# A change to a kernel

A Trainium2 kernel in Tile. Each change is traced through the code before it is run; then its result is given, and at the end why.

## The inputs

From the reference program:

~~~python
D_MODEL = 1024
BATCH = 1
SEQ = 256
DEPTH = 2
GRID_W = 64
CTX_LEN = 256
H_A = 4
DK_A = 128
DV_A = 128
CONV_K = 5
GDN_CHUNK = 64
HQ_B = 8
HKV_B = 2
GROUP_B = HQ_B // HKV_B
DH_B = 64
WINDOW = 128
WIN_BLOCK = 128
ROPE_BASE = 10000.0
H_C = 4
DK_C = 128
DV_C = 128
HGRN_CHUNK = 64
N_GROUPS = 4
EXPERTS_PER_GROUP = 8
N_EXPERTS = N_GROUPS * EXPERTS_PER_GROUP
TOP_K_IN_GROUP = 2
D_EXPERT = 512
MOE_BLOCK = 128
N_BRANCH = 3
DEEPNORM_ALPHA = (2 * DEPTH) ** 0.25
DEEPNORM_BETA = (8 * DEPTH) ** -0.25
LN_EPS = 1e-5
RMS_EPS = 1e-6
L2_EPS = 1e-6
MASK_VALUE = -1e30
F_FLOOR = 1e-30
A_QKV = 2 * H_A * DK_A + H_A * DV_A
IN_SIZES = (A_QKV, 2 * H_A, 2 * H_A, H_A * DV_A,
            HQ_B * DH_B, HKV_B * DH_B, HKV_B * DH_B,
            H_C * DK_C, 2 * H_C * DK_C, H_C * DV_C, H_C * DV_C,
            N_BRANCH * D_MODEL)
D_IN = sum(IN_SIZES)
IN_SPLIT_POINTS = tuple(int(v) for v in np.cumsum(IN_SIZES)[:-1])
F32 = jnp.float32
~~~

The reference program's inputs, by name, type and shape:

~~~text
x: float32 [1, 256, 1024]
c: float32 [1, 1024]
ctx: float32 [1, 256, 1024]
c_ctx: float32 [1024]
w_mod: float32 [2, 1024, 6144]
b_mod: float32 [2, 6144]
w_in: float32 [2, 1024, 8464]
conv_a: float32 [2, 5, 1536]
gdn_a_log: float32 [2, 2, 4]
gdn_dt_bias: float32 [2, 2, 4]
gdn_norm_w: float32 [2, 128]
attn_sink: float32 [2, 8]
hgrn_lb_logits: float32 [2, 2, 512]
hgrn_norm_w: float32 [2, 128]
w_branch_a: float32 [2, 512, 1024]
w_branch_b: float32 [2, 512, 1024]
w_branch_c: float32 [2, 512, 1024]
w_out: float32 [2, 1024, 1024]
ln1_g: float32 [2, 1024]
ln1_b: float32 [2, 1024]
ln2_g: float32 [2, 1024]
ln2_b: float32 [2, 1024]
w_group: float32 [2, 1024, 4]
b_group: float32 [2, 4]
w_router: float32 [2, 1024, 32]
b_router: float32 [2, 32]
w1: float32 [2, 32, 1024, 512]
w3: float32 [2, 32, 1024, 512]
w2: float32 [2, 32, 512, 1024]
~~~

## The kernel

This version passes the check below. Parts that the changes do not touch are left out, as marked.

~~~python
import math
from contextlib import ExitStack
import numpy as np
import concourse.bass as bass
import concourse.tile as tile
from concourse import mybir
from concourse.bass import ds
from concourse._compat import with_exitstack
F32 = mybir.dt.float32
F32R = mybir.dt.float32r
BF16 = mybir.dt.bfloat16
I32 = mybir.dt.int32
AF = mybir.ActivationFunctionType
OP = mybir.AluOpType
AX = mybir.AxisListType
PSUM = bass.MemoryType.PSUM
DRAM = bass.MemoryType.DRAM
P = 128
D = 1024
KD = D // P
T = 512
NB = T // P
CTX = 256
NLAYER = 2
NH = 4
HID = 512
NE = 32
NG = 4
EPG = 8
QKV = 1536
DIN = 8464
C_BETA = 1536
C_GA = 1552
C_BQ, C_BK, C_BV = 2064, 2576, 2704
C_CQ, C_CF, C_CI, C_CG = 2832, 3344, 4368, 4880
C_MG = 5392
ALPHA = (2 * NLAYER) ** 0.25
LN_EPS, RMS_EPS, L2_EPS = 1e-5, 1e-6, 1e-6
ORDER = ((0, 1, 2, 3), (1, 0, 3, 2))
LEVELS = (64, 32, 16, 8, 4, 2, 1)
RB = 64
N_CST = 5
CST_NAMES = ("ident", "ui", "li", "us", "ls")
# ... lines 44 to 48 left out
    lv = [(p // (2 * hb) == f // (2 * hb)) & (p // hb != f // hb) for hb in LEVELS[3:]] + [p == f]
# ... lines 50 to 63 left out
def backbone(ctx: ExitStack, tc: tile.TileContext, a, out, dbg=None, upto=None):
    nc = tc.nc
    dbg = dbg or {}
    def dump(name, src):
        if name in dbg:
            nc.sync.dma_start(dbg[name], src)
    const = ctx.enter_context(tc.tile_pool(name="const", bufs=1))
    wpool = ctx.enter_context(tc.tile_pool(name="wpool", bufs=4))
    dram = ctx.enter_context(tc.tile_pool(name="dscr", bufs=1, space=DRAM))
    psum = ctx.enter_context(tc.tile_pool(name="psum", bufs=1, space=PSUM))
    def ps_tile(shape, tag="mx", name="ps"):
        return psum.tile(shape, F32, tag=tag, name=name, bufs={"pj": 3, "mx": 4, "md": 1}[tag])
    mm = nc.tensor.matmul
    Q = [slice(32 * q, 32 * q + 32) for q in range(4)]
    cst = const.tile([P, N_CST, P], F32, name="cst")
    nc.sync.dma_start(cst, a["cst"])
    ident, ui, li, us, ls = [cst[:, i] for i in range(N_CST)]
    ones = const.tile([P, P], F32, name="ones")
    nc.vector.memset(ones, 1.0)
    X = const.tile([P, NB, D], F32, name="X")
    def transpose(o, i):
        nc.tensor.transpose(o, i, ident[:i.shape[0], :i.shape[0]])
    def rsqrt(pool, y, x, n, tag):
        t = pool.tile([P, n], F32, name="rq_t", tag="sm", bufs=6)
        h = pool.tile([P, n], F32, name="rq_h", tag="sm", bufs=6)
        nc.vector.tensor_scalar(y.bitcast(I32), x.bitcast(I32), 1, None, op0=OP.arith_shift_right)
        nc.vector.tensor_scalar(y.bitcast(I32), y.bitcast(I32), -1.0, float(0x5f3759df), op0=OP.mult, op1=OP.add)
        nc.vector.tensor_scalar(h, x, -0.5, None, op0=OP.mult)
        for _ in range(3):
            nc.vector.tensor_mul(t, y, y)
            nc.vector.tensor_mul(t, t, h)
            nc.vector.scalar_tensor_tensor(y, t, 1.5, y, op0=OP.add, op1=OP.mult)
    def bcast_rows(dst, src_row):
        nc.sync.dma_start(dst, src_row.partition_broadcast(P))
    def load_row(pool, name, src):
        t = pool.tile([P, D], F32, name=name)
        bcast_rows(t, src)
        return t
    def wtile(name="w"):
        return wpool.tile([P, 2048], F32, tag="hl", name=name)
    def rtile(name="raw"):
        return wpool.tile([P, 1024], F32, tag="raw", name=name)
    BOTH = (nc.gpsimd, nc.vector)
# ... lines 107 to 122 left out
    def col_load(src, c0, cn):
        return (lambda dst: nc.sync.dma_start(dst, src[:, c0:c0 + cn].rearrange("(k p) c -> p k c", p=P))), cn
    def cols_unit(src, c0, n, kt=KD, engines=(nc.gpsimd,)):
        w = 128
        return split_unit(kt, [[col_load(src, c, min(w, c0 + n - c))] for c in range(c0, c0 + n, w)], engines)
    work = []
    state = {"unit": None}
    def enqueue(name, prepare, computes):
        u = {"name": name, "prepare": prepare, "w": None}
        for i, f in enumerate(computes):
            work.append((u, i == 0, f))
    def prepared(u):
        if u["w"] is None:
            u["w"] = u["prepare"]()
        return u["w"]
    def fill(n=1):
        for _ in range(min(n, len(work))):
            u, first, f = work.pop(0)
            w = prepared(u)
            if first:
                nxt = next((x for x, _, _ in work if x is not u), None)
                if nxt is not None:
                    prepared(nxt)
            f(w)
            bg(2)
    def need(*names):
        while any(u["name"] in names for u, _, _ in work):
            fill()
    def mm3(ps, st, mv, kt):
        for k in range(kt):
            mm(ps, st[0](k), mv[0](k), start=(k == 0), stop=False)
            mm(ps, st[0](k), mv[1](k), start=False, stop=False)
            mm(ps, st[1](k), mv[0](k), start=False, stop=(k == kt - 1))
    modT = [const.tile([P, 6, 2, KD], F32, name=f"modT{i}") for i in range(NLAYER)]
    bmT = [const.tile([P, 6, KD], F32, name=f"bmT{i}") for i in range(NLAYER)]
    mod_d = [{v: dram.tile([2, D], F32, name=f"mod_d{i}_{v}") for v in (2, 5)} for i in range(NLAYER)]
    sT = const.tile([P, KD, 32], F32, name="sT")
    lnT = const.tile([P, 4, NLAYER, KD], F32, name="lnT")
    def mod_prepare():
        with tc.tile_pool(name="modp", bufs=1) as pool:
            r = pool.tile([4 * NLAYER * KD, P], F32, name="lnr")
# ... lines 164 to 168 left out
            r = pool.tile([16, P], F32, name="cr")
            nc.sync.dma_start(r[0:8], a["c_ctx"].rearrange("(k p) -> k p", p=P))
            nc.sync.dma_start(r[8:16], a["c"].rearrange("b (k p) -> (b k) p", p=P))
            th = pool.tile([16, P], F32, name="cth")
# ... lines 173 to 179 left out
            for i in range(NLAYER):
                b = pool.tile([6 * KD, P], F32, name="bm", tag="bm")
# ... lines 182 to 187 left out
    def mod_steps(l, v, ahead=0):
        hold = {}
        def load(k):
            if k < KD and k not in hold:
                hold[k] = rtile("wmod")
                nc.sync.dma_start(hold[k], a["w_mod"][l, k * P:(k + 1) * P, v * D:(v + 1) * D])
# ... lines 194 to 210 left out
        def finish():
            row = modp.tile([P, 256], F32, name="row", tag="row")
# ... lines 213 to 225 left out
    modp = ctx.enter_context(tc.tile_pool(name="modrow", bufs=1))
    background = []
    def bg(n):
        for _ in range(min(n, len(background))):
            background.pop(0)()
    def mod_rows(pool, l, v, streams):
        t = {s: pool.tile([P, D], F32, name=f"mrow{v}_{s}") for s in streams}
        for s in streams:
            bcast_rows(t[s], mod_d[l][v][s])
        return t
    lbD = dram.tile([2, 2, HID], F32, name="lbD")
    def lower_bounds(pool):
        lg = pool.tile([2, 3, HID], F32, name="lg")
        nc.sync.dma_start(lg[:, 0:2], a["hgrn_lb_logits"])
        nc.vector.tensor_max(lg[:, 2], lg[:, 0], lg[:, 1])
        for i in range(2):
            nc.vector.tensor_sub(lg[:, i], lg[:, i], lg[:, 2])
            nc.scalar.activation(lg[:, i], lg[:, i], AF.Exp)
        nc.vector.tensor_add(lg[:, 2], lg[:, 0], lg[:, 1])
        nc.vector.reciprocal(lg[:, 2], lg[:, 2])
        nc.vector.tensor_mul(lg[:, 0], lg[:, 1], lg[:, 2])
        nc.vector.tensor_scalar(lg[:, 1], lg[:, 0], -1.0, 1.0, op0=OP.mult, op1=OP.add)
        nc.scalar.dma_start(lbD.rearrange("x d h -> d x h"), lg[:, 0:2])
    def scale_shift(l, vsh, norm=None):
        sc, sh = modT[l][:, vsh + 1], modT[l][:, vsh]
        if norm is None:
            return sc, sh
        nl, i = norm
        t = const.tile([P, 2, 2, KD], F32, name=f"ss{l}_{vsh}")
        full = [P, 2, KD]
        nc.gpsimd.tensor_mul(t[:, 0], sc, lnT[:, i, nl][:, None, :].to_broadcast(full))
        nc.gpsimd.tensor_mul(t[:, 1], sc, lnT[:, i + 1, nl][:, None, :].to_broadcast(full))
        nc.gpsimd.tensor_add(t[:, 1], t[:, 1], sh)
        return t[:, 0], t[:, 1]
    def x_T(b0, nb, k):
        ps = ps_tile([P, 512])
        for b in range(nb):
            transpose(ps[:, b * P:(b + 1) * P], X[:, b0 + b, k * P:(k + 1) * P])
        return ps[:, :nb * P]
    def normalise(bs):
        n = len(bs)
        mv = const.tile([P, n, 2], F32, name="bmv", tag="bmv", bufs=2)
        ve, r = [const.tile([P, n], F32, name="bve", tag="bve", bufs=4) for _ in range(2)]
        for i, b in enumerate(bs):
            st = const.tile([P, 2, 6], F32, name="bst", tag="bst", bufs=2)
# ... lines 271 to 275 left out
        nm = const.tile([P, n], F32, name="bnm", tag="bve", bufs=4)
# ... lines 277 to 279 left out
    def affine(eng, b, g_row, b_row):
        eng.tensor_mul(X[:, b], X[:, b], g_row)
        eng.tensor_add(X[:, b], X[:, b], b_row)
# ... lines 283 to 290 left out
    for l in range(NLAYER):
        need_ctx = l < NLAYER - 1
        q0 = 0 if need_ctx else CTX
        blocks = range(q0 // P, NB)
        nq = T - q0
        yD = [dram.tile([HID, T], F32, name=f"yD{l}_{i}") for i in range(3)]
        gD = dram.tile([HID, T], F32, name=f"gaD{l}")
        cgD = dram.tile([HID, T], F32, name=f"gcD{l}")
        bD = dram.tile([768, T], F32, name=f"bD{l}")
        cqD = dram.tile([HID, T], F32, name=f"cqD{l}")
        cfD = dram.tile([T, 1024], F32, name=f"cfD{l}")
        ciD = dram.tile([T, HID], F32, name=f"ciD{l}")
        mgD = dram.tile([3 * D, T], F32, name=f"mgD{l}")
        aD = [[dram.tile([P, NH * P], F32, name=f"aD{l}_{d}_{c}") for c in range(NB)] for d in range(2)]
        proj = ExitStack()
        hpool = proj.enter_context(tc.tile_pool(name=f"hT{l}", bufs=1))
        stage = proj.enter_context(tc.tile_pool(name=f"stage{l}", bufs=3))
        hTr = hpool.tile([P, 2, KD, T], F32R, name="hT")
        ssc, ssh = scale_shift(l, 0, (l - 1, 2) if l else None)
        for s in range(2):
            for k in range(KD):
                tk = slice(s * CTX, s * CTX + CTX)
                ps = x_T(2 * s, 2, k)
                ht = stage.tile([P, CTX], F32, name="ht", tag="st")
# ... lines 315 to 318 left out
        def proj_T(unit, off, n, t0, ps):
            hr, lr = unit
            mm3(ps, (lambda k: hr[:, k, off:off + n], lambda k: lr[:, k, off:off + n]),
                (lambda k: hTr[:, 0, k, t0:], lambda k: hTr[:, 1, k, t0:]), KD)
        def proj_tok(unit, n, b, ps):
            hr, lr = unit
            tk = slice(b * P, (b + 1) * P)
            mm3(ps, (lambda k: hTr[:, 0, k, tk], lambda k: hTr[:, 1, k, tk]),
                (lambda k: hr[:, k, :n], lambda k: lr[:, k, :n]), KD)
        BULK = BOTH
        def bulk_T(name, col_units, dst, t0, silu=False):
            def compute(unit, off, r0):
                ps = ps_tile([P, T], "pj")
                proj_T(unit, off, P, t0, ps[:, t0:])
                st = stage.tile([P, T], F32, name="st", tag="st")
                if silu:
                    nc.scalar.activation(st[:, t0:], ps[:, t0:], AF.Tanh, scale=0.5)
                    nc.vector.scalar_tensor_tensor(st[:, t0:], st[:, t0:], 1.0, ps[:, t0:], op0=OP.add, op1=OP.mult)
                    nc.sync.dma_start(dst[r0:r0 + P, t0:], st[:, t0:])
                else:
                    nc.scalar.activation(st[:, t0:], ps[:, t0:], AF.Copy)
                    nc.scalar.dma_start(dst[r0:r0 + P, t0:], st[:, t0:])
# ... lines 341 to 344 left out
        def units(c0, n):
            return [[[(c, P)], [(c + P, P)]] for c in range(c0, c0 + n, 256)]
        def bulk_tok(name, c0, n, dst):
            def compute(unit, u, bp):
                ps = ps_tile([P, 512], "pj")
                for b in range(2):
                    proj_tok(unit, 256, bp + b, ps[:, b * 256:(b + 1) * 256])
                st = stage.tile([P, 2, 256], F32, name="st", tag="st")
                nc.scalar.activation(st, ps.rearrange("p (b c) -> p b c", b=2), AF.Copy)
                nc.scalar.dma_start(dst[bp * P:(bp + 2) * P, u:u + 256].rearrange("(b p) c -> p b c", p=P), st)
            for u in range(0, n, 256):
                enqueue(name, lambda u=u: cols_unit(a["w_in"][l], c0 + u, 256, KD, BULK),
                        [lambda w, u=u, bp=bp: compute(w, u, bp) for bp in (0, 2)])
        def enqueue_bulk():
            bulk_T("A2", units(C_GA, HID), gD, q0, silu=True)
            bulk_T("B", [[[(C_BQ + 64 * h, 64), (C_BQ + 256 + 64 * h, 64)] for h in (g, g + 1)] for g in (0, 2)], bD, q0)
            bulk_T("B", units(C_BK, 256), bD[HID:], 0)
            bulk_T("C", units(C_CQ, HID), cqD, q0, silu=True)
            bulk_tok("C", C_CF, 1024, cfD)
            bulk_tok("C", C_CI, HID, ciD)
            bulk_T("C2", units(C_CG, HID), cgD, q0, silu=True)
            bulk_T("M", units(C_MG, 3 * D), mgD, q0)
        A = ExitStack()
        pa = A.enter_context(tc.tile_pool(name=f"A{l}", bufs=1))
        def tmp(shape, name="t", dt=F32):
            return pa.tile(shape, dt, name=name, tag="t", bufs=8)
        kT = pa.tile([P, NH, T], F32, name="kT")
        qT = pa.tile([P, NH, T], F32, name="qT")
        ktok = pa.tile([P, NB, NH, P], F32, name="ktok")
        vn = pa.tile([P, NB, NH, P], F32, name="vn")
        Pm = pa.tile([P, 32, P], F32, name="Pm")
        oaccs = {}
        S = pa.tile([P, 2, NH, P], F32, name="S")
        cw = pa.tile([P, 5, 12], F32, name="cw")
        nwA = pa.tile([P, 1], F32, name="nwA")
        ssk = pa.tile([P, NB, NH], F32, name="ssk")
        ssq = pa.tile([P, NB, NH], F32, name="ssq")
        nrm = pa.tile([P, NB, NH], F32, name="nrm")
        beta = pa.tile([P, 2, NB, NH], F32, name="beta")
        gg = pa.tile([P, 2, NB, NH], F32, name="gg")
        s1 = pa.tile([P, 2, NB, NH], F32, name="s1")
        s2 = pa.tile([P, 2, NB, NH], F32, name="s2")
        e3 = pa.tile([P, 3, 2, NB, NH], F32, name="e3")
        neg = pa.tile([P, 2, NB, NH], F32, name="neg")
# ... lines 389 to 395 left out
        def small_gates(unit):
# ... lines 397 to 407 left out
            al = pa.tile([P, 2, NH], F32, name="al")
            db = pa.tile([P, 2, NH], F32, name="db")
# ... lines 410 to 414 left out
            z, y, s, w, q = [pa.tile(n32, F32, name="sg", tag="sm", bufs=6) for _ in range(5)]
# ... lines 416 to 437 left out
        def key_scalars():
            n16 = [P, NB, NH]
            t = pa.tile(n16, F32, name="kn", tag="sm", bufs=6)
            nc.vector.tensor_scalar(t, ssk, L2_EPS, None, op0=OP.add)
            r = pa.tile(n16, F32, name="kr", tag="sm", bufs=6)
            rsqrt(pa, r.rearrange("p b h -> p (b h)"), t.rearrange("p b h -> p (b h)"), 16, "k")
            nc.vector.tensor_mul(nrm, t, r)
            nc.vector.reciprocal(r, t)
            nc.vector.tensor_mul(s1, beta, r[:, None].to_broadcast([P, 2, NB, NH]))
            nc.vector.tensor_mul(s2, s1, e3[:, 1])
        tails = []
        def flush():
            while tails:
                tails.pop(0)()
        def conv_group(unit, off, j):
# ... lines 453 to 459 left out
            rp = pa.tile([P, 2, CTX + 4], F32, name="rp", tag="rp", bufs=2)
# ... lines 461 to 497 left out
        def conv_unit(j):
            enqueue("A", lambda: cols_unit(a["w_in"][l], j * P, 256, KD, (nc.vector,) if j < 8 else (nc.gpsimd,)),
                    [lambda w: conv_group(w, 0, j), lambda w: conv_group(w, P, j + 1)])
# ... lines 501 to 512 left out
        def uc(d, c, h=0):
            return d * 16 + c * 4 + h
        flush()
        def chunk_decay(d, c):
            G = tmp([P, NH, P])
            for h in range(NH):
                nc.gpsimd.tensor_scalar(G[:, h], (ui, li)[d], gg[:, d, c, h:h + 1], None, op0=OP.mult)
            ps = ps_tile([P, NH, P])
            mm(ps, (ls, us)[d], G, start=True, stop=True)
            E = tmp([P, NH, P])
            nc.scalar.activation(E, ps, AF.Exp)
            return E
        E_next = chunk_decay(0, 0)
        for c in range(NB):
# ... lines 527 to 537 left out
            for d in range(2):
                E = E_next
# ... lines 540 to 553 left out
        def sv(shape, name):
            return pa.tile(shape, F32, name=name, tag="sv", bufs=4)
        FW, BW = slice(0, 16), slice(16, 32)
# ... lines 557 to 580 left out
        w32 = pa.tile([P, 16, 32], F32, name="w32")
# ... lines 582 to 604 left out
        L_, R_ = slice(0, 32), slice(32, 64)
# ... lines 606 to 616 left out
        HA, HB = slice(0, 64), slice(64, 128)
# ... lines 618 to 635 left out
        def finish_a(s):
# ... lines 637 to 640 left out
            sso = pa.tile(n8, F32, name="sso", tag="sm", bufs=6)
# ... lines 642 to 645 left out
            t = pa.tile(n8, F32, name="on", tag="sm", bufs=6)
            nc.vector.tensor_scalar(t, ssq[:, bs], RMS_EPS * P, RMS_EPS * P * L2_EPS, op0=OP.mult, op1=OP.add)
            nc.vector.scalar_tensor_tensor(t, sso, 1.0 / P, t, op0=OP.mult, op1=OP.add)
            r = pa.tile(n8, F32, name="onr", tag="sm", bufs=6)
            rsqrt(pa, r.rearrange("p b h -> p (b h)"), t.rearrange("p b h -> p (b h)"), 2 * NH, "o")
            fill()
            for h in range(NH):
                yn = tmp([P, 2, P])
                ps = ps_tile([P, 2, P])
                for c in range(2):
                    nc.vector.tensor_scalar(yn[:, c], oacc[:, c, h], r[:, c, h:h + 1], None, op0=OP.mult)
                    transpose(ps[:, c], yn[:, c])
                gt = tmp([P, CTX])
                nc.sync.dma_start(gt, gD[h * P:(h + 1) * P, tk])
                nc.vector.scalar_tensor_tensor(gt, ps.rearrange("p b t -> p (b t)"), nwA, gt, op0=OP.mult, op1=OP.mult)
                nc.scalar.dma_start(yD[0][h * P:(h + 1) * P, tk], gt)
        seen = set()
        def load_at(st):
            cs = [(d, ORDER[d][st]) for d in range(2)]
            t = sv([P, 2, NH, P], "at")
            for d, c in cs:
                if c * P >= q0:
                    nc.sync.dma_start(t[:, d], aD[d][c].rearrange("p (h i) -> p h i", h=NH))
            return t
        at_next = load_at(0)
        for st in range(NB):
# ... lines 672 to 676 left out
            if outp and st // 2 not in oaccs:
                oaccs[st // 2] = pa.tile([P, 2, NH, P], F32, name="oacc", tag="oacc", bufs=1)
            oc = lambda c: oaccs[c // 2][:, c % 2]
            R = [None, None]
# ... lines 681 to 749 left out
        CI = ExitStack()
        pci = CI.enter_context(tc.tile_pool(name=f"CI{l}", bufs=1))
        lf = pci.tile([P, NB, 1024], F32, name="lf")
        kf = pci.tile([P, NB, 1024], F32, name="kf")
        vC = pci.tile([P, NB, NH, P], F32, name="vC")
        B = ExitStack()
        pb = B.enter_context(tc.tile_pool(name=f"B{l}", bufs=1))
        sink = pb.tile([P, 8], F32, name="sink")
        bcast_rows(sink, a["attn_sink"][l])
        vT = pb.tile([P, T], F32, name="vT")
        nc.sync.dma_start(vT, bD[HID + P:HID + 2 * P])
        qk = pb.tile([P, 5, T], F32, name="qk")
        nc.sync.dma_start(qk[:, 0:4, q0:], bD[0:HID, q0:].rearrange("(g p) t -> p g t", p=P))
        nc.sync.dma_start(qk[:, 4], bD[HID:HID + P])
        rope = pb.tile([P, 2, CTX], F32, name="rope")
        nc.sync.dma_start(rope, a["rope"])
        win = pb.tile([P, 2, CTX], F32, name="win")
# ... lines 767 to 789 left out
        def log_gates():
            for h in range(NH):
                for d in range(2):
                    lv = lf[:, :, d * HID + h * P:d * HID + (h + 1) * P]
                    with tc.issue_after(act[-1].ins):
                        act.append(nc.scalar.activation(lv, lv, AF.Ln))
        vtok = pb.tile([P, NB, P], F32, name="vtok")
        ps = ps_tile([P, NB, P])
# ... lines 798 to 800 left out
        rot = pb.tile([P, 5, CTX], F32, name="rot")
        lat = qk[:, :, CTX:]
        bc5 = [P, 5, CTX]
        nc.vector.stream_shuffle(rot, lat, [(i + 16) % 32 for i in range(32)])
        nc.gpsimd.tensor_mul(rot, rot, rope[:, 1][:, None, :].to_broadcast(bc5))
        nc.vector.tensor_mul(lat, lat, rope[:, 0][:, None, :].to_broadcast(bc5))
        nc.vector.tensor_add(lat, lat, rot)
        yB = pb.tile([P, 4, T], F32, name="yB")
        act = []
        def scores(qb, g):
# ... lines 811 to 813 left out
            for u in range(2):
                hu = slice(64 * u, 64 * u + 64)
                mm(pss[u][:, :n], qk[hu, g, qb * P:(qb + 1) * P], qk[hu, 4, :n], start=True, stop=True)
            sm = pb.tile([P, 4, 2], F32, name="sm", tag="sm", bufs=4)
            mx, ngm, es, den = [sm[:, i] for i in range(4)]
            p = pb.tile([P, 2, 512], F32, name="p", tag="p", bufs=3)
            for u in range(2):
                if nk == 4:
                    nc.vector.tensor_add(pss[u][:, CTX:], pss[u][:, CTX:], win[:, qb - 2])
                nc.vector.tensor_reduce(mx[:, u:u + 1], pss[u][:, :n], axis=AX.X, op=OP.max)
            nc.vector.scalar_tensor_tensor(mx, mx, 0.125, sink[:, g::4], op0=OP.mult, op1=OP.max)
            nc.vector.tensor_scalar(ngm, mx, -1.0, None, op0=OP.mult)
            nc.vector.tensor_sub(es, sink[:, g::4], mx)
            def exps():
                for u in range(2):
                    nc.scalar.activation(p[:, u, :n], pss[u][:, :n], AF.Exp, scale=0.125, bias=ngm[:, u:u + 1],
                                         accum_out=den[:, u:u + 1])
                act.append(nc.scalar.activation(es, es, AF.Exp))
# ... lines 832 to 841 left out
        def weights_T(qb, p):
            nk = 2 if qb < 2 else 4
            pT = pb.tile([P, 2, NB, P], F32, name="pT", tag="pT", bufs=2)
            for u in range(2):
                pt = ps_tile([P, NB, P])
                for b in range(nk):
                    transpose(pt[:, b], p[:, u, b * P:(b + 1) * P])
                nc.scalar.activation(pT[:, u, :nk], pt[:, :nk], AF.Copy)
            return pT
        def outputs(qb, g, pT):
            nk = 2 if qb < 2 else 4
            yp = ps_tile([P, P], "pj")
            for b in range(nk):
                for u in range(2):
                    hu = slice(64 * u, 64 * u + 64)
                    mm(yp[hu], vtok[:, b, hu], pT[:, u, b], start=(b == 0), stop=(b == nk - 1))
            nc.vector.tensor_copy(yB[:, g, qb * P:(qb + 1) * P], yp)
# ... lines 859 to 881 left out
        C = ExitStack()
        pc = C.enter_context(tc.tile_pool(name=f"C{l}", bufs=1))
        nwC = pc.tile([P, 1], F32, name="nwC")
        lvm = pc.tile([P, 5, 32], I32, name="lvm")
# ... lines 886 to 888 left out
        def ct(shape, name, bufs=2):
            return pc.tile(shape, F32, name=name, tag=name, bufs=bufs)
        b0 = blocks[0]
        nblk = len(blocks)
        heads = {}
        def head_begin(h):
            H = heads[h] = {}
            hs = slice(h * P, (h + 1) * P)
            H["qc"] = ct([P, T], "qc", 3)
            nc.sync.dma_start(H["qc"][:, q0:], cqD[hs, q0:])
            bc, kt, qd = H["bc"], H["kt"], H["qd"] = [ct([P, 2, T], x) for x in ("bc", "kt", "qd")]
            cols = [slice(d * HID + h * P, d * HID + (h + 1) * P) for d in range(2)]
            for d in range(2):
                ps = ps_tile([P, NB, P])
# ... lines 903 to 910 left out
            for d in range(2):
                ps = ps_tile([P, NB, P])
                for c in range(NB):
                    mm(ps[:, c], (ls, us)[d], lf[:, c, cols[d]], start=True, stop=True)
                es = ct([P, NB, P], "es")
                nc.scalar.activation(es, ps, AF.Exp)
                nc.gpsimd.tensor_mul(kf[:, :, cols[d]], kf[:, :, cols[d]], es)
            nc.scalar.activation(qd, bc, AF.Exp)
            el = H["el"] = pc.tile([P, 2, NB], F32, name="el", tag="sm", bufs=6)
            for d in range(2):
                nc.vector.tensor_copy(el[:, d], qd[:, d, (P - 1 if d == 0 else 0)::P])
            nc.gpsimd.tensor_mul(qd[:, :, q0:], qd[:, :, q0:],
                                 H["qc"][:, q0:][:, None, :].to_broadcast([P, 2, nq]))
        def head_states(h):
            H = heads[h]
# ... lines 926 to 939 left out
        def halves(t, hb):
            return t[:, q0:].rearrange("p (n s w) -> p n s w", s=2, w=hb)
        def level_decays(h, i):
            H = heads[h]
            E = H["E", i] = ct([P, 2, T], "E", 3)
# ... lines 945 to 949 left out
            bf, bb = halves(H["bc"][:, 0], hb), halves(H["bc"][:, 1], hb)
            rf = bf[:, :, 0, hb - 1:hb].to_broadcast(sh)
            rb = bb[:, :, 1, 0:1].to_broadcast(sh)
            EL, ER = halves(E[:, 0], hb), halves(E[:, 1], hb)
            nc.vector.tensor_sub(EL[:, :, 0], rf, bf[:, :, 0])
# ... lines 955 to 958 left out
        def level_products(h, i):
            H = heads[h]
            E = H["E", i]
            hb = (LEVELS + (0,))[i]
            right = H["qc"]
            if hb:
                right = E[:, 1]
                nc.gpsimd.tensor_mul(E[:, 1, q0:], E[:, 1, q0:], H["qc"][:, q0:])
                EL = halves(E[:, 0], hb)
                for s in range(2):
                    nc.vector.tensor_mul(EL[:, :, s], EL[:, :, s], halves(H["kt"][:, s], hb)[:, :, s])
            if i == 0:
                ps = H["far"] = ps_tile([P, NB, P])
                for c in blocks:
                    tk = slice(c * P, (c + 1) * P)
                    mm(ps[:, c], E[:, 0, tk], right[:, tk], start=True, stop=True)
                return
            if i > 1:
                ps = H["near", i] = ps_tile([P, NB, 32])
            for c in blocks:
                for q in range(4):
                    tk, tq = [slice(c * P + 32 * x, c * P + 32 * x + 32) for x in (q, q ^ 1 if i == 1 else q)]
                    dst = H["far"][Q[q], c, Q[q ^ 1]] if i == 1 else ps[Q[q], c]
                    mm(dst, E[:, 0, tk], right[:, tq], start=True, stop=True)
        def level_select(h, i):
            H = heads[h]
            if i == 1:
                H["at"] = ct([P, NB, P], "at")
                nc.scalar.activation(H["at"][:, b0:], H["far"][:, b0:], AF.Copy)
            elif i == 2:
                H["ad"] = ct([P, NB, 32], "ad")
                nc.vector.tensor_copy(H["ad"][:, b0:], H["near", i][:, b0:])
            elif i:
                nc.vector.copy_predicated(H["ad"][:, b0:], lvm[:, i - 3][:, None, :].to_broadcast([P, nblk, 32]),
                                          H["near", i][:, b0:])
            if i == len(LEVELS):
                for q in range(4):
                    nc.gpsimd.tensor_copy(H["at"][Q[q], b0:, Q[q]], H["ad"][Q[q], b0:])
        def head_out(h):
            H = heads[h]
            po = H["po"] = ps_tile([P, NB, P])
            for c in blocks:
                tk = slice(c * P, (c + 1) * P)
                adds = [(H["qd"][:, d, tk], H["Sc"][:, d, ORDER[d].index(c) - 1])
                        for d in range(2) if ORDER[d].index(c)]
                mm(po[:, c], H["at"][:, c], vC[:, c, h], start=True, stop=not adds)
                for i, (x, y) in enumerate(adds):
                    mm(po[:, c], x, y, start=False, stop=(i == len(adds) - 1))
            sm = pc.tile([P, NB], F32, name="smc", tag="sm", bufs=6)
            yn = H["yn"] = ct([P, NB, P], "es")
            for c in blocks:
                nc.scalar.activation(yn[:, c], po[:, c], AF.Square, accum_out=sm[:, c:c + 1])
            nc.vector.tensor_scalar(sm[:, b0:], sm[:, b0:], 1.0 / P, 4.0 * RMS_EPS, op0=OP.mult, op1=OP.add)
            r = pc.tile([P, NB], F32, name="rc", tag="sm", bufs=6)
            rsqrt(pc, r[:, b0:], sm[:, b0:], nblk, "c")
            for c in blocks:
                nc.vector.tensor_scalar(yn[:, c], po[:, c], r[:, c:c + 1], None, op0=OP.mult)
        def head_store(h):
            H = heads.pop(h)
            ps = ps_tile([P, NB, P])
            for c in blocks:
                transpose(ps[:, c], H["yn"][:, c])
            nc.vector.scalar_tensor_tensor(H["gt"][:, q0:], ps.rearrange("p b t -> p (b t)")[:, q0:], nwC,
                                           H["gt"][:, q0:], op0=OP.mult, op1=OP.mult)
            nc.scalar.dma_start(yD[2][h * P:(h + 1) * P, q0:], H["gt"][:, q0:])
# ... lines 1024 to 1056 left out
        M = ExitStack()
        pm = M.enter_context(tc.tile_pool(name=f"M{l}", bufs=1, side="right"))
        mgr = pm.tile([P, 2, KD, nq], F32R, name="mg")
# ... lines 1060 to 1063 left out
        Y_ = ExitStack()
        py = Y_.enter_context(tc.tile_pool(name=f"Y{l}", bufs=1, side="right"))
        ys_ = []
        for br in range(3):
            yr = py.tile([P, 2, NH, nq], F32R, name=f"y{br}")
            for g in range(0, NH, 2):
                y = py.tile([P, 2, nq], F32, name="y", tag="y", bufs=1)
# ... lines 1071 to 1074 left out
        def branch_unit(br, u):
            w = a["w_branch_" + "abc"[br]][l]
            if br != 1:
                return cols_unit(w, u * 256, 256, 4, BOTH)
            def load(c0):
                def f(dst):
                    for half in range(2):
                        nc.sync.dma_start(dst[64 * half:64 * half + 64],
                                          w[256 * half:256 * half + 256, c0:c0 + P].rearrange("(g p) c -> p g c", p=64))
                return f
            return split_unit(4, [[(load(c), P)] for c in (u * 256, u * 256 + P)], BOTH)
        acc = {}
        def branch_compute(w, br, u, o):
            hr, lr = w
            cg = 2 * u + o
            if br == 0:
                acc[cg] = py.tile([P, nq], F32, name="acc", tag="acc", bufs=4)
# ... lines 1092 to 1094 left out
            gt = pm.tile([P, nq], F32, name="gt", tag="gt", bufs=3)
# ... lines 1096 to 1121 left out
        Z_ = ExitStack()
        pz = Z_.enter_context(tc.tile_pool(name=f"Z{l}", bufs=1, side="right"))
        g1 = mod_rows(pz, l, 2, streams)
        if need_ctx:
            lower_bounds(pz)
        W_ = ExitStack()
        pw = W_.enter_context(tc.tile_pool(name=f"pw{l}", bufs=1))
        wr = pw.tile([P, KD, NG + NE], F32, name="wr")
        nc.sync.dma_start(wr[:, :, 0:NG], a["w_group"][l].rearrange("(k p) c -> p k c", p=P))
        nc.sync.dma_start(wr[:, :, NG:], a["w_router"][l].rearrange("(k p) c -> p k c", p=P))
        br_ = pw.tile([P, NG + NE], F32, name="br_")
        bcast_rows(br_[:, 0:NG], a["b_group"][l])
        bcast_rows(br_[:, NG:], a["b_router"][l])
        QT = 256
        ns = 2 * nq
        nqt = ns // QT
        nxs = 0
        NEW = 6 if need_ctx else 9
        ew = W_.enter_context(tc.tile_pool(name=f"ew{l}", bufs=NEW))
# ... lines 1141 to 1155 left out
        def load_piece(slot):
            i = queue[0]
            if i >= 6 * NE:
                return
            queue[0] += 1
            pieces[i] = fetch(i // 6, i % 6, slot())
            slots[i] = slot
        def reload(e):
            for i in range(6 * e, 6 * e + 6):
                if i in slots:
                    load_piece(slots[i])
        ew_slot = lambda: [ew.tile([P, 2048], F32, name="we", tag="w")]
        hl_slot = lambda: [wtile("we")]
        raw_slot = lambda: [rtile("we") for _ in range(2)]
        def out_compute(w, u, bp):
            hr, lr = w
            cs = slice(u * 256, (u + 1) * 256)
            ps = ps_tile([P, 2, 256], "pj")
            for i in range(2):
                tk = slice((bp + i) * P - q0, (bp + i + 1) * P - q0)
                mm3(ps[:, i], (lambda k: mgr[:, 0, k, tk], lambda k: mgr[:, 1, k, tk]),
                    (lambda k: hr[:, k], lambda k: lr[:, k]), KD)
            t = pz.tile([P, 2, 256], F32, name="ot", tag="ot", bufs=3)
            nc.vector.scalar_tensor_tensor(t, ps, 0.5, g1[bp // 2][:, cs][:, None, :].to_broadcast([P, 2, 256]),
                                           op0=OP.mult, op1=OP.mult)
            nc.vector.scalar_tensor_tensor(X[:, bp:bp + 2, cs], X[:, bp:bp + 2, cs], ALPHA, t,
# ... lines 1182 to 1205 left out
        nb = nt // P
        b0 = q0 // P
        E_ = ExitStack()
        pe = E_.enter_context(tc.tile_pool(name=f"E{l}", bufs=1, side="right"))
        XS = pe.tile([P, KD, ns + RB], F32, name="XS")
# ... lines 1211 to 1215 left out
        wgt = pe.tile([P, 2, nb], F32, name="wgt")
        pos = pe.tile([P, 2, nb], F32, name="pos")
        posi = pe.tile([P, 2, nb], I32, name="posi")
        cnt_i = pe.tile([1, 2, NE], I32, name="cnt_i")
        def block_pool(stack, bufs):
            return stack.enter_context(tc.tile_pool(name=f"px{l}_{bufs}", bufs=bufs, side="right"))
        px = block_pool(E_, 2) if nqt <= 2 else None
        R_ = ExitStack()
        pr = R_.enter_context(tc.tile_pool(name=f"R{l}", bufs=1, side="right"))
        io = pr.tile([P, QT], F32, name="io")
        nc.gpsimd.iota(io, pattern=[[1, QT]], base=0, channel_multiplier=0, allow_small_or_imprecise_dtypes=True)
        qoff = pr.tile([P, nqt], F32, name="qoff")
        nc.gpsimd.iota(qoff, pattern=[[QT, nqt]], base=0, channel_multiplier=0, allow_small_or_imprecise_dtypes=True)
        rk = pr.tile([P, NE], F32, name="rk")
        nc.gpsimd.tensor_scalar(rk, io[:, :NE], -1.0, 100.0, op0=OP.mult, op1=OP.add)
        b16 = pr.tile([P, 2, P], BF16, name="b16")
        nc.gpsimd.tensor_copy(b16[:, 0], us)
# ... lines 1233 to 1235 left out
        def half_tile(dt, name):
            return pr.tile([P, nt], dt, name=name, tag="h", bufs=2 * KD)
        h2T = [half_tile(F32, "h2T") for _ in range(KD)]
        lg = pr.tile([P, nb, NG + NE], F32, name="lg")
        for s in streams:
            for k in range(KD):
                tk = slice(s * CTX - q0, s * CTX - q0 + CTX)
                nc.scalar.activation(h2T[k][:, tk], x_T(2 * s, 2, k), AF.Identity, bias=ssh[:, s, k:k + 1],
                                     scale=ssc[:, s, k:k + 1])
            lgp = ps_tile([P, 2, NG + NE])
            for i in range(2):
                b = 2 * s - b0 + i
                for k in range(KD):
                    mm(lgp[:, i], h2T[k][:, b * P:(b + 1) * P], wr[:, k], start=(k == 0), stop=(k == KD - 1))
            nc.vector.tensor_add(lg[:, 2 * s - b0:2 * s - b0 + 2], lgp,
                                 br_[:, None, :].to_broadcast([P, 2, NG + NE]))
            bg(4)
        h2r = []
        for k in range(KD):
            ps = ps_tile([P, nb, P])
            for b in range(nb):
                transpose(ps[:, b], h2T[k][:, b * P:(b + 1) * P])
            hi, lo = [half_tile(F32R, x).rearrange("p (b c) -> p b c", b=nb) for x in ("h2hi", "h2lo")]
            nc.scalar.activation(hi, ps, AF.Copy)
            nc.vector.tensor_sub(lo, ps, hi)
            h2r.append((hi, lo))
        def first_max(vals, n, oh, m):
            shp = [P, nb, n]
            eq = pr.tile(shp, F32, name="eq", tag="eq", bufs=2)
            mx = pr.tile([P, nb], F32, name="mxi", tag="sm", bufs=8)
            nc.vector.tensor_reduce(m, vals, axis=AX.X, op=OP.max)
            nc.vector.tensor_tensor(eq, vals, m[:, :, None].to_broadcast(shp), OP.is_equal)
            nc.vector.tensor_mul(eq, eq, rk[:, None, :n].to_broadcast(shp))
            nc.vector.tensor_reduce(mx, eq, axis=AX.X, op=OP.max)
            nc.vector.tensor_tensor(oh, eq, mx[:, :, None].to_broadcast(shp), OP.is_equal)
        def sml(name):
            return pr.tile([P, nb], F32, name=name, tag="sm", bufs=8)
        ohg = pr.tile([P, nb, NG], F32, name="ohg")
        gm, gw, m1, m2 = [pr.tile([P, nb], F32, name=n) for n in ("gm", "gw", "m1", "m2")]
        first_max(lg[:, :, 0:NG], NG, ohg, gm)
        s4 = [P, nb, NG, EPG]
        ml = pr.tile([P, nb, NE], F32, name="ml")
        ml4 = ml.rearrange("p b (g e) -> p b g e", g=NG)
        pen = pr.tile([P, nb, NG], F32, name="pen")
        nc.vector.tensor_scalar(pen, ohg, 1.0, 1e30, op0=OP.subtract, op1=OP.mult)
        nc.vector.tensor_mul(ml4, lg[:, :, NG:].rearrange("p b (g e) -> p b g e", g=NG),
                             ohg[:, :, :, None].to_broadcast(s4))
        nc.vector.tensor_add(ml4, ml4, pen[:, :, :, None].to_broadcast(s4))
        oh = [pr.tile([P, nb, NE], F32, name=f"oh{i}") for i in range(2)]
        first_max(ml, NE, oh[0], m1)
        nc.vector.scalar_tensor_tensor(ml, oh[0], -3e30, ml, op0=OP.mult, op1=OP.add)
        first_max(ml, NE, oh[1], m2)
        asg = pr.tile([P, nb, NE], BF16, name="asg")
        nc.vector.tensor_add(asg, oh[0], oh[1])
        prk = ps_tile([P, nb, NE])
        for b in range(nb):
            for bb in range(b):
                mm(prk[:, b], b16[:, 1], asg[:, bb], start=(bb == 0), stop=False)
            mm(prk[:, b], b16[:, 0], asg[:, b], start=(b == 0), stop=True)
        pct = ps_tile([P, 2, NE])
        for b in range(nb):
            mm(pct[:, 0], b16[:, 1], asg[:, b], start=(b == 0), stop=(b == nb - 1))
        pcc = ps_tile([NE, 1])
        for b in range(nb):
            mm(pcc, asg[:, b], b16[:, 1, 0:1], start=(b == 0), stop=(b == nb - 1))
        ccol = pr.tile([NE, P], F32, name="ccol")
        nc.vector.tensor_copy(ccol, pcc.to_broadcast([NE, P]))
        mm(pct[:, 1], ccol, us[:NE, :NE], start=True, stop=True)
        cs_ = pr.tile([P, 2, NE], F32, name="cs_")
        nc.vector.tensor_copy(cs_, pct)
        nc.vector.tensor_copy(cnt_i, cs_[0:1])
        pall = pr.tile([P, nb, NE], F32, name="pall")
        nc.vector.tensor_add(pall, prk, cs_[:, 1][:, None, :].to_broadcast([P, nb, NE]))
        for i in range(2):
            nc.vector.tensor_mul(oh[i], oh[i], pall)
            nc.vector.tensor_reduce(pos[:, i], oh[i], axis=AX.X, op=OP.add)
        nc.vector.tensor_copy(posi, pos)
        bg(4)
        posq = pr.tile([P, 2, nb, nqt], F32, name="posq")
        nc.vector.tensor_sub(posq, pos[:, :, :, None].to_broadcast([P, 2, nb, nqt]),
                             qoff[:, None, None, :].to_broadcast([P, 2, nb, nqt]))
        def permute(q):
            on = pr.tile([P, nb, QT], F32R, name="on", tag="on", bufs=2)
            for b in range(nb):
                o1 = pr.tile([P, QT], F32, name="o1", tag="o1", bufs=2)
                nc.vector.tensor_scalar(o1, io, posq[:, 0, b, q:q + 1], None, op0=OP.is_equal)
                nc.vector.scalar_tensor_tensor(on[:, b], io, posq[:, 1, b, q:q + 1], o1, op0=OP.is_equal, op1=OP.add)
            for kp in range(0, KD, 2):
                ps = ps_tile([P, 2, QT], "pj")
                for i in range(2):
                    for b in range(nb):
                        for x in range(2):
                            mm(ps[:, i], h2r[kp + i][x][:, b], on[:, b], start=(b == 0 and x == 0),
                               stop=(b == nb - 1 and x == 1))
                sl = slice(q * QT, (q + 1) * QT)
                if kp % 4:
                    nc.vector.tensor_copy(XS[:, kp:kp + 2, sl], ps)
# ... lines 1333 to 1339 left out
        eg = pr.tile([P, nb, NG], F32, name="eg")
        nc.vector.tensor_sub(eg, lg[:, :, 0:NG], gm[:, :, None].to_broadcast([P, nb, NG]))
        nc.scalar.activation(eg, eg, AF.Exp)
        nc.vector.tensor_reduce(gw, eg, axis=AX.X, op=OP.add)
# ... lines 1344 to 1351 left out
        WHY = "a slot is counted once, so start and count stay within the slots"
        ysD = dram.tile([ns + RB, D], F32, name=f"ysD{l}")
# ... lines 1354 to 1356 left out
        def expert_block(px, e, off, piece=None, rb=RB):
# ... lines 1358 to 1361 left out
            nj = HID // P // ng
            grp = [slice(g * rb, (g + 1) * rb) for g in range(ng)]
            if isinstance(off, int):
                xt = XS[:, :, off:off + rb]
            else:
                xt = px.tile([P, KD, RB], F32, name="xt")[:, :, :rb]
                nc.vector.tensor_copy(xt, XS[:, :, ds(off, rb)])
            ph = ps_tile([P, 2, nj * P])
            for i, w in enumerate((w1, w3)):
                for k in range(KD):
                    for g in range(ng):
                        mm(ph[grp[g], i], xt[:, k], w(k, g * nj * P, nj * P),
                           start=(k == 0), stop=(k == KD - 1), tile_position=(0, g * rb))
            hd = px.tile([P, 256], F32, name="hd")[:, :nj * P]
            nc.scalar.activation(hd, ph[:, 0], AF.Silu)
# ... lines 1377 to 1380 left out
            hh = px.tile([P, 2, P], F32, name="hh")[:, :nj]
# ... lines 1382 to 1384 left out
            for f in range(ng):
                for j in range(nj):
                    k = nj * f + j
                    for g in range(ng):
                        mm(py[grp[g]], hh[:, j, grp[f]], w2(k, g * nd, nd), start=(k == 0), stop=(k == 3),
                           tile_position=(0, g * rb))
            yo = px.tile([P, 512], F32, name="yo")[:, :nd]
            nc.scalar.activation(yo, py, AF.Copy)
            nc.gpsimd.dma_start(ysD[ds(off, rb)].rearrange("s (g c) -> g s c", g=ng), yo)
        def counted(i, e, top):
            return nc.values_load(cnt_i[0:1, i, e:e + 1], min_val=0, max_val=top, skip_runtime_bounds_check_because=WHY)
        def more(i):
            return nc.s_assert_within(i, 0, ns, skip_runtime_bounds_check_because=WHY)
# ... lines 1398 to 1413 left out
        ew2 = E_.enter_context(tc.tile_pool(name=f"ew2{l}", bufs=NE2, side="right"))
        px = px or block_pool(E_, 2)
        ew2_slot = lambda: [ew2.tile([P, 2048], F32, name="we", tag="w")]
        def streamed(e):
            t = ew2_slot()
            last = [None, None]
            def piece(j):
                if last[0] != j:
                    last[:] = [j, fetch(e, j, t)]
                return last[1]
            return piece
# ... lines 1425 to 1428 left out
        for _ in range(NE2):
            load_piece(ew2_slot)
        for e in range(1, NE):
            cnt, off = counted(0, e, nt), counted(1, e, ns)
            with tc.If(cnt > RB // 2) as large:
# ... lines 1434 to 1444 left out
        F_ = ExitStack()
        pf = F_.enter_context(tc.tile_pool(name=f"F{l}", bufs=1))
        g2 = mod_rows(pf, l, 5, streams)
        yg = {}
        for b in range(nb):
            for i in range(2):
                t = yg[b, i] = pf.tile([P, D], F32, name="yg", tag="yg", bufs=2 * nb)
                nc.gpsimd.indirect_dma_start(out=t, out_offset=None, in_=ysD,
                                             in_offset=bass.IndirectOffsetOnAxis(ap=posi[:, i, b:b + 1], axis=0))
        for b in range(nb):
            y0, y1 = yg[b, 0], yg[b, 1]
            nc.scalar.activation(y0, y0, AF.Copy, scale=wgt[:, 0, b:b + 1])
            nc.vector.scalar_tensor_tensor(y0, y1, wgt[:, 1, b:b + 1], y0, op0=OP.mult, op1=OP.add)
            (nc.vector if b == nb - 1 else nc.gpsimd).tensor_mul(y0, y0, g2[(b0 + b) // 2])
            nc.vector.scalar_tensor_tensor(X[:, b0 + b], X[:, b0 + b], ALPHA, y0, op0=OP.mult, op1=OP.add)
            if b % 2:
                normalise([b0 + b - 1, b0 + b])
        if l == NLAYER - 1:
            lng, lnb = load_row(pf, "lng2", a["ln2_g"][l]), load_row(pf, "lnb2", a["ln2_b"][l])
            for b in range(nb):
                affine(nc.vector, b0 + b, lng, lnb)
                nc.sync.dma_start(out[0, b * P:(b + 1) * P], X[:, b0 + b])
        F_.close()
        E_.close()
# ... lines 1469 to 1471 left out
INPUTS = ["x", "c", "ctx", "c_ctx", "w_mod", "b_mod", "w_in", "conv_a", "gdn_a_log", "gdn_dt_bias", "gdn_norm_w",
          "attn_sink", "hgrn_lb_logits", "hgrn_norm_w", "w_branch_a", "w_branch_b", "w_branch_c", "w_out",
          "ln1_g", "ln1_b", "ln2_g", "ln2_b", "w_group", "b_group", "w_router", "b_router", "w1", "w3", "w2"]
def kernel(**inputs):
# ... lines 1476 to 1480 left out
    aps = {k.split("_", 1)[1]: nc.dram_tensor(k, v.shape, mybir.dt.from_np(v.dtype), kind="ExternalInput").ap()
           for k, v in arrays.items()}
    out = nc.dram_tensor("out_0", (1, 256, D), F32, kind="ExternalOutput").ap()
# ... lines 1484 to 1488 left out
~~~

## The check

Each version is built for the chip and then run in the instruction-level simulator with its race detector on. The run must end, and the outputs must be finite and agree with the reference within bounds. A version can fail by a data race, a semaphore race, a deadlock, NaN or inf, wrong values, a read of memory that it has not written, or a refusal by the build. The simulator fills memory that was never written with NaN and refuses most reads of bytes that still belong to an earlier tile. Tile gives a tile its slot at its first write; tiles of one tag take their slots in the order in which the code first writes them, while other ready work may be reordered; a deadlock over slots is found when the kernel is built.

## Change 1, to the kernel above

~~~diff
--- before.py
+++ after.py
@@ -1242,13 +1242,23 @@
                 tk = slice(s * CTX - q0, s * CTX - q0 + CTX)
                 nc.scalar.activation(h2T[k][:, tk], x_T(2 * s, 2, k), AF.Identity, bias=ssh[:, s, k:k + 1],
                                      scale=ssc[:, s, k:k + 1])
-            lgp = ps_tile([P, 2, NG + NE])
+            lT = ps_tile([P, CTX])
+            tk = slice(s * CTX - q0, s * CTX - q0 + CTX)
+            for k in range(KD):
+                mm(lT[64 * (k % 2):64 * (k % 2) + NG + NE], wr[:, k], h2T[k][:, tk], start=(k < 2), stop=(k >= KD - 2),
+                   tile_position=(0, 64 * (k % 2)))
+            ls_ = pr.tile([P, CTX], F32, name="ls", tag="o1", bufs=2)
+            for x in range(2):
+                xs = slice(64 * x, 64 * x + NG + NE)
+                nc.vector.tensor_copy(ls_[xs], lT[xs])
+            lgp = ps_tile([P, 2, 2, 64])
             for i in range(2):
-                b = 2 * s - b0 + i
-                for k in range(KD):
-                    mm(lgp[:, i], h2T[k][:, b * P:(b + 1) * P], wr[:, k], start=(k == 0), stop=(k == KD - 1))
-            nc.vector.tensor_add(lg[:, 2 * s - b0:2 * s - b0 + 2], lgp,
-                                 br_[:, None, :].to_broadcast([P, 2, NG + NE]))
+                for x in range(2):
+                    xs = slice(64 * x, 64 * x + NG + NE)
+                    nc.tensor.transpose(lgp[:, i, x, :NG + NE], ls_[xs, i * P:(i + 1) * P], ident[xs, xs])
+            lv = lg[:, 2 * s - b0:2 * s - b0 + 2]
+            nc.vector.tensor_add(lv, lgp[:, :, 0, :NG + NE], br_[:, None, :].to_broadcast([P, 2, NG + NE]))
+            nc.vector.tensor_add(lv, lv, lgp[:, :, 1, :NG + NE])
             bg(4)
         h2r = []
         for k in range(KD):
~~~

### Trace

1. The diff has one hunk, inside `for s in streams`; its parts in order:
- New PSUM tile `lT = ps_tile([P, CTX])`, tag "mx" (4 slots), 256 fp32 = 1 KiB per partition, one bank; `tk` is recomputed.
- New matmul loop over k: `wr[:, k]` stationary (128×36), `h2T[k][:, tk]` moving (256 columns), output at partitions 0:36 or 64:100, new start and stop flags, `tile_position=(0, 64*(k%2))`.
- New SBUF tile `ls_`, pool `pr`, tag "o1", bufs=2, filled by two VectorE copies.
- `lgp` becomes `[P, 2, 2, 64]`, 256 fp32 = 1 KiB, one "mx" bank.
- The token-stationary matmuls give way to four TensorE transposes into `lgp`, with `ident[xs, xs]`.
- One VectorE add becomes two into `lv`.

2. Indices. NG + NE = 36. Layer 0: q0 = 0, b0 = 0; s = 0 gives tk 0:256, s = 1 gives 256:512. Layer 1: q0 = 256, b0 = 2, s = 1 gives tk 0:256 and `lv = lg[:, 0:2]`. The definitions of `streams` and `nt` are left out. The activation loop above writes `h2T[k][:, tk]` for all 8 k before the new matmuls read that same slice. `wr` is written by the two DMAs over columns 0:4 and 4:36.

3. Two accumulation groups in the one bank of `lT`. Does the second start clear the first group's bits?
- k=0: partitions 0:36, start. k=1: partitions 64:100, start.
- k=2, k=4: 0:36, neither flag. k=3, k=5: 64:100, neither flag.
- k=6: 0:36, stop. k=7: 64:100, stop.
The Trainium skill, page "PSUM — Partial Sum Buffer", states that a starting matmul clears the written-bits of the bank only on the 32-partition quadrants it writes, and that groups in different quadrants are independent. M = 36 rounds to 64 partitions: k=0 clears quadrants 0–1, k=1 clears quadrants 2–3. The regions are disjoint, so the even sum (k 0,2,4,6) and the odd sum (k 1,3,5,7) each accumulate intact.

4. Do these eight matmuls collide in the bank? All have `lhsT` and `rhs` starting at partition 0, so the row position is 0 throughout; they differ only in column tile, 0 or 64, which equals the output's start partition. Different column tiles writing disjoint partitions of one bank are allowed by that same page. The moving size is 256 ≤ 512 and both operands are F32. Legal and free of conflict.

5. Copies. `nc.vector.tensor_copy(ls_[xs], lT[xs])` runs for xs = 0:36 and 64:100, exactly the partitions written in step 3, all 256 columns. Both are on VectorE, which may read PSUM; Tile orders them after the writes of the bank, these being a pair of different engines. Partitions 36:64 and 100:128 of `lT` and `ls_` stay unwritten and no new line reads them.

6. Tag "o1". `ls_` is 256 fp32, and the existing `o1 = pr.tile([P, QT], F32, ..., tag="o1", bufs=2)` has QT = 256: equal size, equal bufs, no SBUF growth. Layer 0 takes slot 0 for s=0 and slot 1 for s=1. Each is released after its four transposes, which depend on nothing from `permute`. The first `o1` in `permute` then finds a slot, so there is no cycle. The name `ls_` does not shadow `ls`. The name `lv` in `log_gates` is local to that function.

7. Tag "mx". Per stream the order is eight `x_T` tiles, then `lT`, then `lgp`. Each `x_T` tile is released by its activation. `lT` is released by the two copies, before `lgp` is first written. `lgp` is released by the two adds. What `bg(4)` runs comes from `mod_steps`, partly left out. On the printed lines no more than a few of the four slots are held, and none waits on a later tile.

8. The transposes, by hand, in program order:
- (i=0, x=0): input `ls_[0:36, 0:128]`, identity `ident[0:36, 0:36]`, output `lgp` columns 0:36, partitions 0:128.
- (0, 1): input `ls_[64:100, 0:128]`, identity `ident[64:100, 64:100]`, columns 64:100.
- (1, 0): input partitions 0:36, columns 128:164.
- (1, 1): input partitions 64:100, columns 192:228.
The diagonal block `ident[64:100, 64:100]` is a 36×36 identity starting on the same partition as the data, so the operands agree. Output `[128, 36]` matches the transposed input. Each transpose is a single overwrite of its own columns; nothing accumulates, so clearing bits is harmless.

9. Which array rows do these transposes use, and may they share a bank? The Trainium skill, page "TensorE: Matmul & The Clock Gate", states that a transpose is a matmul, that the row of the tile position follows the partition where the operands start in SBUF, and that matmuls in distinct row groups run concurrently, a few nanoseconds apart. The x=0 transposes contract over partitions 0:36, row position 0; the x=1 transposes over 64:100, row position 64. These are different row tiles. Both write all 128 output partitions, so all four quadrants, of the single bank of `lgp` (bytes 0–143, 256–399, 512–655, 768–911 of 2 KiB). The PSUM page cited above says different row tiles cannot access one bank at the same time, that software must synchronise them, that the rule goes by bank × quadrant and not by address, and that the error was measured from 4 fp32 columns per matmul; here there are 36.

10. What orders (0,0) before (0,1)? They write disjoint columns and neither reads the other's output, so no data dependency exists. Two TensorE instructions under Tile get queue order only. In-order start and in-order end do not exclude overlap in time. The wait of (0,1) on the second copy is on VectorE and says nothing of (0,0) having completed. From (0,1) to (1,0) and from (1,0) to (1,1) there is no wait at all, since both copies are already observed. Three neighbouring pairs per stream switch row tile inside one bank, unordered. By contrast, `scores` sends its row tiles to separate tiles, `mm(pss[u][:, :n], qk[hu, ...` (allocation left out). This is a PSUM bank conflict, first met at layer 0, first stream.

11. The adds. First: `lgp[:, :, 0, :36]` plus `br_` into `lv`; second: `lv` plus `lgp[:, :, 1, :36]`. Each has one PSUM input, and each reads only columns written in step 8; the padding columns 36:64 are never read. The read-after-write on `lv` is tracked by Tile. Block i holds tokens tk.start + 128·i, matching `lg[:, 2*s - b0 + i]`. The value is bias + even sum + odd sum, the old logits with another summation order; only a near tie in routing could feel it.

12. Removed block: the old matmuls read `h2T` and `wr` and wrote `lgp`; the dependencies are derived again from the new accesses, and no explicit wait went with them.

13. Weighing. Shapes, flags, slots and written bytes close in steps 2–8 and 11. The one fault found is in steps 9–10: unordered writes from row tiles 0 and 64 into one bank of `lgp`, present on every schedule. A build refusal over operand placement has no support in the printed lines. The forecast is a data race, reported as a PSUM bank conflict at the transposes.

Verdict before the run: it fails with a data race (chance of passing: 14 in 100).

### Result

The version failed with a data race.

~~~text
PsumBankConflict: PSUM bank conflict (core 0): PE WRITE(ps_7678) and the earlier PE WRITE(ps_7678) both use PSUM bank 1, partitions 0-31, and nothing orders them: the earlier instruction is PE instruction #4196 and engine PE is only synchronized with PE instructions through #4195. PSUM collision: two Tensor Engine matmuls from different row tiles (stationary operands at SBUF partitions 0 and 64, tiling mode 64x128) write the same PSUM bank quadrant (partitions 0-127 and 0-127) without ordering. The PE array runs different row tiles of one tiling mode concurrently; on trn2 this is NRT error 1004 (PSUM_COLLISION) at 4 or more fp32 columns per matmul and silently wrong sums at 1-2 columns.
Prior Instruction I-7679 :  PE Matmult wait:S[DVE_49]>=1082 out=[dt.float32@ps_7678_set:[[256, 128], [1, 36]]] in=[dt.float32@cst_66_set:[[640, 36], [1, 36]], dt.float32@ls_7675_set:[[256, 36], [1, 128]]] start_tensor_calc=True stop_tensor_calc=True is_transpose=True tile_size=(64, 128) tile_position=(0, 0) 
Current Instruction I-7680 :  PE Matmult wait:S[DVE_49]>=1083 out=[dt.float32@ps_7678_set+64:[[256, 128], [1, 36]]] in=[dt.float32@cst_66_set+41024:[[640, 36], [1, 36]], dt.float32@ls_7675_set+16384:[[256, 36], [1, 128]]] start_tensor_calc=True stop_tensor_calc=True is_transpose=True tile_size=(64, 128) tile_position=(64, 0) 
~~~

## Trying a fix

Steps 9 and 10 found it: I-7679 and I-7680 are the i=0 transposes for x=0 and x=1, from SBUF partitions 0 and 64, writing bank 1 of `ps_7678` (`lgp`) unordered. Here each row tile gets its own PSUM tile.

~~~diff
--- before.py
+++ after.py
@@ -1252,12 +1252,12 @@
                 xs = slice(64 * x, 64 * x + NG + NE)
                 nc.vector.tensor_copy(ls_[xs], lT[xs])
-            lgp = ps_tile([P, 2, 2, 64])
+            lgp = [ps_tile([P, 2, 64]) for _ in range(2)]
             for i in range(2):
                 for x in range(2):
                     xs = slice(64 * x, 64 * x + NG + NE)
-                    nc.tensor.transpose(lgp[:, i, x, :NG + NE], ls_[xs, i * P:(i + 1) * P], ident[xs, xs])
+                    nc.tensor.transpose(lgp[x][:, i, :NG + NE], ls_[xs, i * P:(i + 1) * P], ident[xs, xs])
             lv = lg[:, 2 * s - b0:2 * s - b0 + 2]
-            nc.vector.tensor_add(lv, lgp[:, :, 0, :NG + NE], br_[:, None, :].to_broadcast([P, 2, NG + NE]))
-            nc.vector.tensor_add(lv, lv, lgp[:, :, 1, :NG + NE])
+            nc.vector.tensor_add(lv, lgp[0][:, :, :NG + NE], br_[:, None, :].to_broadcast([P, 2, NG + NE]))
+            nc.vector.tensor_add(lv, lv, lgp[1][:, :, :NG + NE])
             bg(4)
         h2r = []
~~~

Two live PSUM tiles never share a bank, so row tile 0 writes only `lgp[0]` and row tile 64 only `lgp[1]`. Tag "mx" now serves three tiles, `lT` and the pair, from its four slots, and each is released by its copies or its add. The remaining risk is a later fault that the conflict hid, such as a routing near tie moved by the new summation order; that seems small. Chance of passing: 90 in 100.

The patched version passed the check.

The run confirms the repair in the simulator, with its race detector on; the patched version was not run on a chip. The patch cures the fault: row tiles 0 and 64 write separate PSUM tiles, with no added wait between them, and the change's matmuls, copies and sums stay. It gives up one more of the four "mx" slots while both tiles are live.

## Why change 1 failed

The deciding rule comes from the message and from the Trainium skill, page "PSUM — Partial Sum Buffer": different row tiles of one tiling mode may not write one bank quadrant unordered, even at disjoint columns. At 36 columns a chip raises error 1004, so it is harmed too. Before the change, the matmuls into `lgp` all had operands starting at partition 0, hence one row position.

The trace in hindsight. Steps 9 and 10 decided it. One clause of step 7 is false: `lT` is not always released before `lgp` is first written, because I-7679 waits only on `S[DVE_49]>=1082`, the first copy, while `lT` is held until the second. The two tiles can be live together, which four "mx" slots allow, so the verdict is untouched. With the split, `lT` can be live together with `lgp[0]`, and `lgp[0]` with `lgp[1]`, which the four slots still allow. The runs also settle that the build accepts `ident[xs, xs]` at partition 64. The patched version keeps the start flags and tile positions of steps 3 and 4 and the tags of steps 6 and 7, and the simulator accepts them. Steps 2, 7 and 10 rested in part on left-out lines (`streams`, `nt`, `mod_steps`, `pss`) and said so.

To carry over. When a change adds TensorE matmuls or transposes whose SBUF operands start at different partitions, such as 0 and 64, check whether their outputs share a PSUM bank and quadrant: queue order and disjoint columns do not separate row tiles of one tiling mode. Column tiles writing disjoint quadrants of one bank are the allowed case.
